# A change to a kernel

A Trainium2 kernel in raw Bass. Each change is traced through the code before it is run; then its result is given, and at the end why.

## The inputs

From the reference program:

~~~python
D_MODEL = 1024
BATCH = 1
SEQ = 512
DEPTH = 1
HEAD_DIM = 64
SWA_Q_HEADS = 8
SWA_KV_HEADS = 2
SWA_WINDOW = 128
FOX_HEADS = 8
BLOCK = 128
ROPE_THETA = 10000.0
N_EXPERTS = 32
TOP_K = 4
D_FF_EXPERT = D_MODEL
SWIGLU_LIMIT = 7.0
SWIGLU_ALPHA = 1.702
EPS = 1e-6
NEG = -1e30
ATTN_SCALE = HEAD_DIM ** -0.5
SWA_Q_W = SWA_Q_HEADS * HEAD_DIM
SWA_KV_W = SWA_KV_HEADS * HEAD_DIM
FOX_W = FOX_HEADS * HEAD_DIM
IN_SPLITS = (SWA_Q_W, SWA_KV_W, SWA_KV_W, FOX_W, FOX_W, FOX_W, FOX_HEADS, 2 * D_MODEL)
IN_W = SWA_Q_W + 2 * SWA_KV_W + 3 * FOX_W + FOX_HEADS + 2 * D_MODEL
kernel_name = "hybrid_swa_sink_fox_moe_block"
_drawn_inputs = setup_inputs
def setup_inputs(seed: int = 0) -> dict:
    key = jax.random.key(seed)
    ks = jax.random.split(key, 24)
    f32 = jnp.float32
    def nrm(k, shape, scale):
        return jax.random.normal(k, shape, f32) * scale
    L = DEPTH
    return {
        "x": nrm(ks[0], (BATCH, SEQ, D_MODEL), 1.0),
        "positions": (jnp.arange(SEQ, dtype=jnp.int32)[None, :]
                      + jax.random.randint(ks[1], (BATCH, 1), 0, 4096, dtype=jnp.int32)),
        "norm1_g": 1.0 + nrm(ks[2], (L, D_MODEL), 0.02),
        "w_in": nrm(ks[3], (L, D_MODEL, IN_W), D_MODEL ** -0.5),
        "b_forget": 3.0 + nrm(ks[4], (L, FOX_HEADS), 0.5),
        "b_gate": nrm(ks[5], (L, 2 * D_MODEL), 0.02),
        "q_norm_swa": 1.0 + nrm(ks[6], (L, HEAD_DIM), 0.02),
        "k_norm_swa": 1.0 + nrm(ks[7], (L, HEAD_DIM), 0.02),
        "sinks": nrm(ks[8], (L, SWA_Q_HEADS), 0.5),
        "q_norm_fox": 1.0 + nrm(ks[9], (L, HEAD_DIM), 0.02),
        "k_norm_fox": 1.0 + nrm(ks[10], (L, HEAD_DIM), 0.02),
        "w_o_swa": nrm(ks[11], (L, SWA_Q_W, D_MODEL), SWA_Q_W ** -0.5),
        "w_o_fox": nrm(ks[12], (L, FOX_W, D_MODEL), FOX_W ** -0.5),
        "w_out": nrm(ks[13], (L, D_MODEL, D_MODEL), D_MODEL ** -0.5),
        "norm2_g": 1.0 + nrm(ks[14], (L, D_MODEL), 0.02),
        "w_router": nrm(ks[15], (L, D_MODEL, N_EXPERTS), D_MODEL ** -0.5),
        "b_router": nrm(ks[16], (L, N_EXPERTS), 0.01),
        "w_gate_up": nrm(ks[17], (L, N_EXPERTS, D_MODEL, 2 * D_FF_EXPERT), D_MODEL ** -0.5),
        "b_gate_up": nrm(ks[18], (L, N_EXPERTS, 2 * D_FF_EXPERT), 0.01),
        "w_down": nrm(ks[19], (L, N_EXPERTS, D_FF_EXPERT, D_MODEL), D_FF_EXPERT ** -0.5),
        "b_down": nrm(ks[20], (L, N_EXPERTS, D_MODEL), 0.01),
    }
def setup_inputs(seed=0):
    import zlib
    import numpy as np
    out = dict(_drawn_inputs(seed))
    spreads = {}
    factors = {'b_gate': 4.408,
     'q_norm_swa': 3.457,
     'k_norm_swa': 3.969,
     'sinks': 31.057,
     'k_norm_fox': 3.563,
     'b_gate_up': 8.0,
     'b_down': 8.0}
    for name, (base, spread) in spreads.items():
        noise = np.random.default_rng([zlib.crc32(name.encode()), seed]).standard_normal(out[name].shape)
        drawn = base * np.exp(spread * noise) if base else spread * noise
        out[name] = __import__('jax').numpy.asarray(drawn.astype(out[name].dtype))
    for name, factor in factors.items():
        out[name] = (out[name] * factor).astype(out[name].dtype)
    return out
~~~

## The kernel

This version passes the check below. Parts that the changes do not touch are left out, as marked.

~~~python
from contextlib import ExitStack
import numpy as np
import concourse.bass as bass
from concourse import mybir
F32 = mybir.dt.float32
F32R = mybir.dt.float32r
BF16 = mybir.dt.bfloat16
I32 = mybir.dt.int32
ALU = mybir.AluOpType
ACT = mybir.ActivationFunctionType
AX = mybir.AxisListType
P = 128
HD = 64
ROPE_THETA = 10000.0
TOP_K = 4
LIMIT = 7.0
ALPHA = 1.702
EPS = 1e-6
NEG = -1e30
SCALE = HD ** -0.5
GW = 256
SLOTS = 96
MAGIC = 12582912.0
TWO_PI = 2.0 * np.pi
# ... lines 25 to 27 left out
def bc(ap, axis, n):
    new = ap.unsqueeze(axis)
    shape = list(new.shape)
    shape[axis] = n
    return new.broadcast_to(shape)
def hybrid_block(nc, x, positions, norm1_g, w_in, b_forget, b_gate, q_norm_swa, k_norm_swa, sinks,
                 q_norm_fox, k_norm_fox, w_o_swa, w_o_fox, w_out, norm2_g, w_router, b_router,
                 w_gate_up, b_gate_up, w_down, b_down, out):
    T, D = x.shape[1:]
    NB, KD = T // P, D // P
    HF = b_forget.shape[1]
    HQ = sinks.shape[1]
    QW, FW = HQ * HD, HF * HD
    KV = (w_in.shape[2] - QW - 3 * FW - HF - 2 * D) // (2 * HD)
    KVW = KV * HD
    QKV = QW + 2 * KVW + 3 * FW
    E, F = w_gate_up.shape[1], w_down.shape[2]
    F2 = 2 * F
    assert (NB, KD, HQ, HF, KV, E, F, QKV) == (4, 8, 8, 8, 2, 32, 1024, 2304)
    KA, VA, QF = QW, QW + KVW, QW + 2 * KVW
    KF, VF = QF + FW, QF + 2 * FW
    FL, GATE = QKV, QKV + HF
    SWA_H, FOX_H = HQ + KV, 2 * HF
    N_QKV, N_GATE, N_O, N_OUT = QKV // GW, 2 * D // GW, D // GW, D // GW
    G_GATE, G_O = N_QKV, N_QKV + N_GATE
    G_OUT = G_O + N_O
    G_END = G_OUT + N_OUT
    MAX_EXTRA = T * TOP_K // SLOTS
    LEVELS = -(-T // SLOTS) - 1
    ITEMS = E + MAX_EXTRA + 1
    N_AT, LAST_AT = 63, 62
# ... lines 59 to 63 left out
    with ExitStack() as ctx:
# ... lines 65 to 67 left out
            def __init__(self, size):
                self.start, self.end = Region.top, Region.top + size
                self.at = self.start
                Region.top = self.end
                assert self.end <= nc.sbuf_usable_end, (self.end, nc.sbuf_usable_end)
            def rewind(self, offset=0):
                self.at = self.start + offset
            def put(self, name, shape, dt=F32):
                size = int(np.prod(shape[1:])) * (2 if dt == BF16 else 4)
                t = nc.alloc_sbuf_tensor_at(name, shape, dt, offset=self.at)
                self.at += (size + 31) // 32 * 32
                assert self.at <= self.end, (name, self.at - self.end)
                return t
        K = 1024
# ... lines 82 to 94 left out
        o_tok = hold.put("o_tok", [P, NB, QW + FW])
# ... lines 96 to 111 left out
        x_tok = xreg.put("x_tok", [P, NB, D])
# ... lines 113 to 122 left out
        oT_h = r1.put("oT_h", [P, KD, T], F32R)
        oT_l = r1.put("oT_l", [P, KD, T], F32R)
# ... lines 125 to 142 left out
        zero_rows = r2.put("zero_rows", [SLOTS, D])
        r2.at -= D * 4
        gu_tok = r2.put("gu_tok", [SLOTS, 2, F // 2])
        c_hi = work.put("c_hi", [P, T], F32R)
# ... lines 147 to 171 left out
        HN = SWA_H + FOX_H
        ident = const.put("ident", [P, P])
# ... lines 174 to 187 left out
        c_rows = const.put("c_rows", [P, T], F32R)
# ... lines 189 to 235 left out
        ps = ctx.enter_context(nc.psum_tensor("ps", [P, 8, 512], F32))
# ... lines 237 to 239 left out
        h2_dram = nc.dram_tensor("h2_dram", (T, D), F32, kind="Internal").ap()
        acc_dram = nc.dram_tensor("acc_dram", (T + SLOTS, D), F32, kind="Internal").ap()
        BIG = 8.0 * T
# ... lines 243 to 249 left out
        def sem(name):
            return ctx.enter_context(nc.semaphore(name))
# ... lines 252 to 263 left out
        split_hi, split_lo = sem("split_hi"), sem("split_lo")
        group_done, group_out = sem("group_done"), sem("group_out")
# ... lines 266 to 268 left out
        lf_ready, c_ps, c_hi_ready, c_ready = sem("lf_ready"), sem("c_ps"), sem("c_hi_ready"), sem("c_ready")
# ... lines 270 to 274 left out
        snk_in, snk_exp, o_out = sem("snk_in"), sem("snk_exp"), sem("o_out")
        oT_ps, oT_hi, oT_ready = sem("oT_ps"), sem("oT_hi"), sem("oT_ready")
# ... lines 277 to 281 left out
        logits_ps, r_shifted, r_exp, picked = sem("logits_ps"), sem("r_shifted"), sem("r_exp"), sem("picked")
        place_ps, gates_ready, gateT_ps, gateT_ready = (sem("place_ps"), sem("gates_ready"), sem("gateT_ps"),
                                                        sem("gateT_ready"))
        bdn_ps, bdn_out, acc_set = sem("bdn_ps"), sem("bdn_out"), sem("acc_set")
        items_ready, zero_ready = sem("items_ready"), sem("zero_ready")
        sel_ready, list_ps, idx_ready, xg_in = sem("sel_ready"), sem("list_ps"), sem("idx_ready"), sem("xg_in")
        xT_ps, xT_ready = sem("xT_ps"), sem("xT_ready")
        gu_used = [sem(f"gu_used{k}") for k in range(KD)]
# ... lines 290 to 300 left out
        def gu_chunk(k):
            return gu_head[:, k, :] if k < 6 else gu_tail[:, k - 6, :]
        def split_columns(chunk):
            return chunk.rearrange("p (a b n) -> p a b n", a=2, b=2)[:, :, 1, :]
        def gu_low(k):
            return split_columns(gu_head_l[:, k, :] if k < 6 else gu_tail_l[:, k - 6, :])
        units = [(c, b, h) for c in range(NB) for b in (0, 1) for h in range(8)]
        NU = len(units)
        QKT = [(s, j) for s in range(4) for j in range((HQ // 2, KV, HF // 2, HF // 2)[s])]
        QKT_BANK = (4, 5, 2, 3)
        def width(n):
            c, fox, _ = units[n]
            return (c + 1) * P if fox else min(c + 1, 2) * P
# ... lines 314 to 347 left out
            def load_gu(e, k):
                src = w_gu_v[e, k] if isinstance(e, int) else w_gu_v[bass.ds(e, 1), k].rearrange("a p n -> (a p) n")
                sp.dma_start(gu_chunk(k), src).then_inc(gu_in[k], 16)
            def load_dn(e, j):
                src = w_dn_v[e, j] if isinstance(e, int) else w_dn_v[bass.ds(e, 1), j].rearrange("a p k n -> (a p) k n")
                sp.dma_start(wdn[:, j, :, :], src).then_inc(dn_in[j], 16)
# ... lines 354 to 393 left out
        def _(pool):
            steps = [0]
            def then(ins):
                steps[0] += 1
                ins.then_inc(pool_step, 1)
                pool.wait_ge(pool_step, steps[0])
# ... lines 400 to 431 left out
            g.tensor_scalar(spare[:, :], tok_f[:, 0:1], float(T), None, ALU.add).then_inc(consts, 1)
            pool.wait_ge(var_ready, 1)
            g.tensor_tensor(rstd[:, 0, :], ssq[:, 0, :], minus_half[:, 0, 0:NB], ALU.pow).then_inc(rstd_ready, 1)
            for c in range(NB):
                pool.wait_ge(hs_var, c + 1)
                g.tensor_tensor(hs_r[:, c, :], hs_sum[:, c, :], minus_half[:, c, :], ALU.pow).then_inc(hs_rstd, 1)
            pool.wait_ge(group_done, G_END)
            g.memset(zero_rows[:, :], 0.0).then_inc(zero_ready, 1)
            pool.wait_ge(var_ready, 2)
            g.tensor_tensor(rstd[:, 1, :], ssq[:, 1, :], minus_half[:, 0, 0:NB], ALU.pow).then_inc(rstd_ready, 1)
            def gather():
                g.indirect_dma_start(out=xg[:, :], out_offset=None, in_=h2_dram[:, :],
                                     in_offset=bass.IndirectOffsetOnAxis(ap=idx_g[:, :], axis=0)).then_inc(xg_in, 16)
            def add_rows(n, column):
                pool.wait_ge(consts, 1)
                pool.wait_ge(y_ready, n + 1)
                g.tensor_copy(idx_s[:, :], idx_all[:, column]).then_inc(idx_s_ready, 1)
                pool.wait_ge(acc_set, 32)
                pool.wait_ge(idx_s_ready, n)
                g.indirect_dma_start(out=acc_dram[:, :],
                                     out_offset=bass.IndirectOffsetOnAxis(ap=idx_s[:, :], axis=0),
                                     in_=ysb[:, :], in_offset=None, compute_op=ALU.add).then_inc(added, 16)
                pool.wait_ge(added, n * 16)
                pool.sem_inc(y_free, 1)
            pool.sem_inc(y_free, 1)
            pool.wait_ge(h2_stored, 16 * NB)
            pool.wait_ge(idx_ready, 1)
            gather()
            pool.wait_ge(idx_ready, 2)
            pool.wait_ge(xT_ps, 1)
            gather()
            pool.wait_ge(items_ready, 1)
            n_items = pool.value_load(items[0:1, N_AT:N_AT + 1], min_val=E, max_val=E + MAX_EXTRA)
            with pool.Fori(1, n_items) as i:
                pool.wait_ge(idx_ready, i + 2)
                pool.wait_ge(xT_ps, i + 1)
                pool.sem_inc(turn, 1)
                gather()
# ... lines 470 to 472 left out
        def _(act):
# ... lines 474 to 478 left out
            for c in range(NB):
                act.wait_ge(x_in[c], 16)
                sc.activation(hn_tok[:, c, :], x_tok[:, c, :], ACT.Square,
                              accum_out=ssq[:, 0, c:c + 1]).then_inc(squared, 1)
            def split_high(g):
                act.wait_ge(stage_in[g % 2], stage_waits[g])
                if g >= 2:
                    act.wait_ge(group_done, g - 1)
                sc.copy(st_h[:, g % 2], st_w[:, g % 2]).then_inc(split_hi, 1)
            split_high(0)
            act.wait_ge(wfl_in, 16)
            act.wait_ge(consts, 1)
            sc.copy(wfl_hl[:, :, 0:32], wfl[:, :, :]).then_inc(wfl_hi, 1)
            split_high(1)
            act.wait_ge(vcol_ready, 1)
            for k in range(KD):
                act.wait_ge(hT_ps, k + 1)
                sc.activation(hT_h[:, k, :], ps[:, k % 4, :], ACT.Identity,
                              scale=vcol[:, k:k + 1]).then_inc(hT_hi, 1)
            for g in range(G_GATE):
                if g >= 1:
                    split_high(g + 1)
                act.wait_ge(group_done, g + 1)
                sc.copy(tok[:, :, g * GW:(g + 1) * GW],
                        ps[:, g % 2 * 2:g % 2 * 2 + 2, :].rearrange("p b (c n) -> p (b c) n", c=2)).then_inc(group_out, 1)
            for g in range(G_GATE, G_O):
                c = g - G_GATE
                split_high(g + 1)
                if c < NB:
                    act.wait_ge(group_out, G_GATE)
                    if c >= 1:
                        act.wait_ge(sq_read, c)
                    sc.activation(sq[:, 0:SWA_H * HD], tok[:, c, 0:SWA_H * HD], ACT.Square)
                    sc.activation(sq[:, SWA_H * HD:], tok[:, c, QF:QF + FOX_H * HD], ACT.Square).then_inc(heads_sq, 1)
                if c == 0:
                    act.wait_ge(ang_ready, 1)
                    sc.activation(sin_t[:, :, :], ang[:, :, :], ACT.Sin)
                    sc.activation(cos_t[:, :, :], ang[:, :, :], ACT.Sin, scale=0.5).then_inc(sin_ready, 1)
                if c == 4:
                    act.wait_ge(fl_abs, 1)
                    sc.activation(fl_a[:, :, :], fl_a[:, :, :], ACT.Exp, scale=-1.0).then_inc(fl_exp, 1)
                    act.wait_ge(fl_exp, 1)
                    sc.activation(fl_a[:, :, :], fl_a[:, :, :], ACT.Ln, bias=1.0).then_inc(fl_ln, 1)
                act.wait_ge(group_done, g + 1)
                for d in (0, 1):
                    j = 2 * c + d
                    ins = sc.activation(gates_T[:, j, :], ps[:, g % 2 * 2 + d, :], ACT.Sigmoid,
                                        bias=vcol[:, 16 + j:17 + j])
                ins.then_inc(group_out, 1)
            split_high(G_O + 1)
            act.wait_ge(c_ps, 1)
            sc.activation(c_hi[:, :], ps[:, 7, :], ACT.Copy, scale=-1.0 / SCALE)
            for r in (0, 64):
                ins = sc.activation(c_rows[r:r + 32, :], ps[r:r + 32, 7, :], ACT.Copy, scale=-1.0 / SCALE)
            ins.then_inc(c_hi_ready, 1)
            for n in range(1, len(QKT), 2):
                s, j = QKT[n]
                act.wait_ge(qkT_ps, n + 1)
                dst, src = (qaT, kaT, qfT, kfT)[s][:, j, :], ps[:, QKT_BANK[n % 4], :]
                scale = 1.0 if s < 2 else g_fx[:, s - 2:s - 1]
                sc.activation(dst, src, ACT.Identity, scale=scale).then_inc(qkT_out[1], 1)
            for n in range(NU):
                act.wait_ge(shift, n + 1)
                if n >= 3:
                    act.wait_ge(pT_ps, n - 2)
                w = width(n)
                sc.activation(p_sb[:, n % 3, 0:w], ps[:, n % 4, 0:w], ACT.Exp, bias=nb[:, n:n + 1],
                              scale=SCALE, accum_out=den[:, n:n + 1]).then_inc(probs, 1)
                if n % 16 == 9:
                    act.wait_ge(snk_in, n // 16 + 1)
                    sc.activation(snk[:, :], snk[:, :], ACT.Exp).then_inc(snk_exp, 1)
            for k in range(KD):
                act.wait_ge(oT_ps, k + 1)
                sc.copy(oT_h[:, k, :], ps[:, k % 4, :]).then_inc(oT_hi, 1)
            for g in range(G_O, G_OUT):
                if g > G_O:
                    split_high(g + 1)
                for j in (2 * (g - G_O), 2 * (g - G_O) + 1):
                    act.wait_ge(m_sum, j + 1)
                    sc.copy(mT_h[:, j, :], merge_s[:, j % 2, :]).then_inc(m_hi, 1)
            def keep_odd(k):
                act.wait_ge(h2T_ps, k + 1)
                sc.activation(h2T[:, k, :], ps[:, 5, :], ACT.Identity,
                              scale=vcol[:, 8 + k:9 + k]).then_inc(h2T_out[1], 1)
            for m in range(N_OUT):
                if m + 1 < N_OUT:
# ... lines 565 to 579 left out
            act.wait_ge(gateT_ps, 1)
            sc.copy(gateT[:, :], ps[:, 5, 0:P]).then_inc(gateT_ready, 1)
            def sigmoid(i, first=False):
                act.wait_ge(g_ready, i + 1)
                if not first:
                    act.wait_ge(gs_ready, i)
                sc.activation(act_s[:, :, :], act_g[:, :, :], ACT.Sigmoid, scale=ALPHA).then_inc(sig_ready, 1)
            def down_high(n, js=range(4)):
                for j in js:
                    act.wait_ge(consts, 1)
                    act.wait_ge(dn_in[j], n * 16)
                    sc.copy(wdn_h[:, j], wdn[:, j]).then_inc(dn_hi, 1)
            def act_high(i):
                act.wait_ge(a_whole, i + 1)
                sc.copy(aT_h[:, :, :], aT[:, :, :]).then_inc(a_hi, 1)
            def gate_up_high(n, ks):
                for k in ks:
                    act.wait_ge(consts, 1)
                    act.wait_ge(gu_in[k], n * 16 + 16)
                    if k < 4:
                        act.wait_ge(gu_used[k + 4], n)
                    else:
                        act.wait_ge(gu_used[k - 4], n + 1)
                    sc.copy(gu_hi[:, k % 4], split_columns(gu_chunk(k))).then_inc(gu_hi_done, 1)
            def rows_high(n):
                act.wait_ge(xT_ready, n + 1)
                sc.copy(xT_h[:, :, :], xT[:, :, :]).then_inc(xT_hi, 1)
            def keep_rows(i):
                act.wait_ge(rows_done, i)
                for half in (0, 1):
                    sc.copy(gu_tok[:, half, :], ps[0:SLOTS, 1 + 2 * half, :]).then_inc(rows_kept, 1)
            def weigh(n, column):
                act.wait_ge(consts, 1)
                act.wait_ge(dn_used[3], n)
                act.wait_ge(y_free, n)
                sc.activation(ysb[:, :].rearrange("p (b n) -> p b n", b=2), ps[0:SLOTS, 4:6, :], ACT.Identity,
                              scale=gate_all[:, column]).then_inc(y_ready, 1)
            act.wait_ge(bdn_out, 8)
            act.dma_start(acc_dram[0:T, :].rearrange("(c p) d -> p c d", p=P), x_tok[:, :, :]).then_inc(acc_set, 16)
            act.wait_ge(zero_ready, 1)
            act.dma_start(acc_dram[T:T + SLOTS, :], zero_rows[:, :]).then_inc(acc_set, 16)
            act.sem_inc(gu_hi_done, KD)
            act.sem_inc(dn_hi, 4)
            rows_high(1)
            sigmoid(0, first=True)
            act.wait_ge(acc_set, 32)
            gate_up_high(1, range(4))
            act_high(0)
            act.wait_ge(items_ready, 1)
            def act_item(i, ahead=True):
                for j in range(4):
                    down_high(i, (j,))
                    gate_up_high(i, (4 + j,))
                keep_rows(i)
                if ahead:
                    rows_high(i + 1)
                    gate_up_high(i + 1, range(4))
                sigmoid(i)
                if ahead:
                    act_high(i)
                weigh(i, bass.ds(i - 1, 1))
# ... lines 641 to 647 left out
        def _(dve):
            v = nc.vector
            steps = [0]
            def then(ins):
                steps[0] += 1
                ins.then_inc(dve_step, 1)
                dve.wait_ge(dve_step, steps[0])
            def split_low(g):
                dve.wait_ge(split_hi, g + 1)
                v.tensor_tensor(st_l[:, g % 2], st_w[:, g % 2], st_h[:, g % 2].bitcast(F32),
                                ALU.subtract).then_inc(split_lo, 1)
# ... lines 659 to 701 left out
            heads_f = [tok[:, c, QF:QF + FOX_H * HD].rearrange("p (h d) -> p h d", d=HD) for c in range(NB)]
            for g in range(G_GATE, G_O):
                c = g - G_GATE
                split_low(g + 1)
                if c < NB:
                    dve.wait_ge(heads_sq, c + 1)
                    v.tensor_reduce(hs_sum[:, c, :], sq[:, :].rearrange("p (h d) -> p h d", d=HD),
# ... lines 709 to 743 left out
                        ins = v.scalar_tensor_tensor(out=lf[:, :, at:at + HF], in0=fl[:, :, :], scalar=0.0,
                                                     in1=fl_a[:, :, :], op0=ALU.min, op1=ALU.subtract)
                    ins.then_inc(lf_ready, 1)
            split_low(G_O + 1)
            dve.wait_ge(c_hi_ready, 1)
            for r in (32, 96):
                ins = v.scalar_tensor_tensor(out=c_rows[r:r + 32, :], in0=ps[r:r + 32, 7, :], scalar=-1.0 / SCALE,
                                             in1=c_hi[r:r + 32, :].bitcast(F32), op0=ALU.mult, op1=ALU.subtract)
            ins.then_inc(c_ready, 1)
            for n in range(0, len(QKT), 2):
                s, j = QKT[n]
                dve.wait_ge(qkT_ps, n + 1)
                dst, src = (qaT, kaT, qfT, kfT)[s][:, j, :], ps[:, QKT_BANK[n % 4], :]
                scale = 1.0 if s < 2 else g_fx[:, s - 2:s - 1]
                v.tensor_scalar(dst, src, scale, None, ALU.mult).then_inc(qkT_out[0], 1)
            def finish_block(u):
                c, b = u // 2, u % 2
                dve.wait_ge(probs, 8 * u + 8)
                sums = den[:, 8 * u:8 * u + 8]
                if b == 0:
                    dve.wait_ge(snk_exp, c + 1)
                    then(v.tensor_tensor(sums, sums, snk[:, :], ALU.add))
                then(v.reciprocal(rden[:, 8 * u:8 * u + 8], sums))
                dve.wait_ge(pv_done, 8 * u + 8)
                v.tensor_tensor(o_tok[:, c, b * QW:(b + 1) * QW].rearrange("p (h d) -> p h d", d=HD),
                                ps[:, 6 + b, :].rearrange("p (h d) -> p h d", d=HD),
                                bc(rden[:, 8 * u:8 * u + 8], 2, HD), ALU.mult).then_inc(o_out, 1)
            for n in range(NU + 5):
                if n < NU:
# ... lines 773 to 781 left out
                if n < NU:
# ... lines 783 to 786 left out
                    else:
                        v.tensor_scalar(nb[:, n:n + 1], mx[:, n:n + 1], -SCALE, None, ALU.mult).then_inc(shift, 1)
                    if b == 0 and h == 7:
                        dve.wait_ge(shift, n + 1)
                        v.tensor_tensor(snk[:, :], sink_bc[:, :], nb[:, n - 7:n + 1], ALU.add).then_inc(snk_in, 1)
                if n >= 12 and (n - 12) % 8 == 0:
                    finish_block((n - 12) // 8)
            for k in range(KD):
                dve.wait_ge(oT_hi, k + 1)
                v.tensor_tensor(oT_l[:, k, :], ps[:, k % 4, :], oT_h[:, k, :].bitcast(F32), ALU.subtract).then_inc(oT_ready, 1)
            def merge_low(j):
                dve.wait_ge(m_hi, j + 1)
                v.tensor_tensor(mT_l[:, j, :], merge_s[:, j % 2, :], mT_h[:, j, :].bitcast(F32),
                                ALU.subtract).then_inc(m_ready, 1)
            for g in range(G_O, G_OUT):
                if g > G_O:
                    split_low(g + 1)
                for d in (0, 1):
                    if d == 0:
                        dve.wait_ge(half_done, g - G_O + 1)
                    else:
                        dve.wait_ge(group_done, g + 1)
# ... lines 809 to 820 left out
            def keep_even(k):
                dve.wait_ge(h2T_ps, k + 1)
                v.tensor_scalar(h2T[:, k, :], ps[:, 4, :], vcol[:, 8 + k:9 + k], None, ALU.mult).then_inc(h2T_out[0], 1)
# ... lines 824 to 875 left out
            def pick(i, first=False):
                if not first:
                    dve.wait_ge(list_ps, i)
                for c in range(NB):
                    ins = v.tensor_scalar(sel[:, c, :], iota_f[:, 0:SLOTS],
                                          slot_tab[:, c, i:i + 1] if isinstance(i, int) else slot_tab[:, c, bass.ds(i, 1)],
                                          None, ALU.is_equal)
                ins.then_inc(sel_ready, 1)
            def index(i, first=False):
                col = slice(i, i + 1) if isinstance(i, int) else bass.ds(i, 1)
                dve.wait_ge(list_ps, i + 1)
                if not first:
                    dve.wait_ge(xg_in, i * 16)
                v.tensor_scalar(idx_g[:, :], list_v[:, 0:1], BIG, float(T - 1), ALU.add, ALU.min)
                v.tensor_scalar(idx_all[:, col], list_v[:, 0:1], BIG, spare[0:SLOTS, :], ALU.add, ALU.min)
                v.tensor_copy(gate_all[:, col], list_v[:, 1:2]).then_inc(idx_ready, 1)
            def move_rows(i, first=False):
                dve.wait_ge(xT_ps, i + 1)
                if not first:
                    dve.wait_ge(gu_used[KD - 1], i)
                v.tensor_tensor(xT[:, :, :], xT_ps_v, bc(vcol[:, 8:8 + KD], 2, SLOTS), ALU.mult).then_inc(xT_ready, 1)
            def rows_low(n):
                dve.wait_ge(xT_hi, n)
                v.tensor_tensor(xT_l[:, :, :], xT[:, :, :], xT_h[:, :, :].bitcast(F32), ALU.subtract).then_inc(xT_split, 1)
            def gate_up_low(n, ks):
                for k in ks:
                    dve.wait_ge(gu_hi_done, n * KD + (k + 1))
                    v.tensor_tensor(gu_low(k), split_columns(gu_chunk(k)), gu_hi[:, k % 4].bitcast(F32),
                                    ALU.subtract).then_inc(gu_split, 1)
            def activate(i, e, first=False, ahead=True):
                at = bgu[:, e, :] if isinstance(e, int) else bgu[:, bass.ds(e, 1), :].rearrange("p a j -> p (a j)")
                if not first:
                    dve.wait_ge(a_ready, i)
                if first:
                    dve.wait_ge(gu_used[KD - 1], 1)
                else:
                    dve.wait_ge(gu_turned, i)
                v.tensor_tensor(act_g[:, :, :], gu_v[:, 0:KD], bc(at[:, 0:KD], 2, SLOTS), ALU.add).then_inc(g_biased, 1)
                v.tensor_tensor(act_u[:, :, :], gu_v[:, KD:2 * KD], bc(at[:, KD:2 * KD], 2, SLOTS), ALU.add).then_inc(gu_out, 1)
                dve.wait_ge(g_biased, i + 1)
                v.tensor_scalar(act_g[:, :, :], act_g[:, :, :], LIMIT, None, ALU.min).then_inc(g_ready, 1)
                dve.wait_ge(gu_out, i + 1)
                v.tensor_scalar(act_u[:, :, :], act_u[:, :, :], LIMIT, -LIMIT, ALU.min, ALU.max).then_inc(u_ready, 1)
                if ahead:
                    rows_low(i + 1)
                    gate_up_low(i + 1, range(4))
                dve.wait_ge(sig_ready, i + 1)
                v.tensor_tensor(act_g[:, :, :], act_g[:, :, :], act_s[:, :, :], ALU.mult).then_inc(gs_ready, 1)
                dve.wait_ge(gs_ready, i + 1)
                dve.wait_ge(u_ready, i + 1)
                if not first:
                    dve.wait_ge(dn_used[3], i)
                v.scalar_tensor_tensor(out=aT[:, :, :], in0=act_u[:, :, :], scalar=1.0, in1=act_g[:, :, :],
                                       op0=ALU.add, op1=ALU.mult).then_inc(a_whole, 1)
                if ahead:
                    dve.wait_ge(a_hi, i + 1)
                    v.tensor_tensor(aT_l[:, :, :], aT[:, :, :], aT_h[:, :, :].bitcast(F32),
                                    ALU.subtract).then_inc(a_ready, 1)
            def down_low(n, js=range(4)):
                for j in js:
                    dve.wait_ge(dn_hi, n * 4 + (j + 1))
                    v.tensor_tensor(wdn_l[:, j], wdn[:, j], wdn_h[:, j].bitcast(F32),
                                    ALU.subtract).then_inc(dn_lo, 1)
            def add_bias(c):
                for m in (2 * c, 2 * c + 1):
                    n0 = m % 2 * 512
                    dve.wait_ge(bdn_ps, m + 1)
                    v.tensor_tensor(x_tok[:, c, n0:n0 + 512], x_tok[:, c, n0:n0 + 512], ps[:, 4 + m % 2, :],
                                    ALU.add).then_inc(bdn_out, 1)
# ... lines 945 to 979 left out
                    add_bias(c + 1)
            dve.sem_inc(gu_split, KD)
            dve.sem_inc(dn_lo, 4)
            move_rows(1)
            activate(0, 0, first=True)
            dve.wait_ge(bdn_out, 8)
            v.memset(need[:, 0:1], 0.0).then_inc(y_ready, 1)
            def dve_item(i, ahead=True):
                e = dve.value_load(items[0:1, bass.ds(i, 1)], min_val=0, max_val=E - 1)
                pick(i + 1)
                for j in range(4):
                    down_low(i, (j,))
                    gate_up_low(i, (4 + j,))
                    if j == 1:
                        index(i + 1)
                move_rows(i + 1)
                activate(i, e, ahead=ahead)
# ... lines 997 to 1001 left out
        def _(pe):
            pe.wait_ge(ident_done, 1)
            pe.wait_ge(rows_in, 64)
            pe.transpose(ps[:, 6, 0:32], vec_rows[:, :], ident[0:32, 0:32]).then_inc(rows_ps, 1)
            for j in range(2 * KD):
                ins = pe.transpose(ps[:, 7, j * E:(j + 1) * E], bgu_rows[:, j * P:(j + 1) * P], ident[0:E, 0:E])
# ... lines 1008 to 1016 left out
            def rows_times_group(dst, xh, xl, wh, wl, waits):
                n = xh.shape[1]
                for k in range(n):
                    if waits:
                        pe.wait_ge(m_ready, k + 1)
                    pe.matmul(dst, xh[:, k], wh[:, k], start=(k == 0), stop=False)
                    pe.matmul(dst, xh[:, k], wl[:, k], start=False, stop=False)
                    ins = pe.matmul(dst, xl[:, k], wh[:, k], start=False, stop=(k == n - 1))
                return ins
            def group_times_rows(dst, wh, wl, xh, xl):
                n = wh.shape[1]
                for k in range(n):
                    pe.matmul(dst, wh[:, k], xh[:, k], start=(k == 0), stop=False)
                    pe.matmul(dst, wh[:, k], xl[:, k], start=False, stop=False)
                    ins = pe.matmul(dst, wl[:, k], xh[:, k], start=False, stop=(k == n - 1))
                return ins
            def token_group(bank, buffer, xh, xl, waits=False):
                for c in range(NB):
                    dst = ps[:, bank + c // 2, c % 2 * GW:(c % 2 + 1) * GW]
                    s = slice(c * P, (c + 1) * P)
                    ins = rows_times_group(dst, xh[:, :, s], xl[:, :, s], st_h[:, buffer], st_l[:, buffer],
                                           waits and c == 0)
                ins.then_inc(group_done, 1)
# ... lines 1040 to 1043 left out
            with pe.Fori(0, G_GATE // 2 - 1) as pair:
                for b in (0, 1):
                    pe.wait_ge(split_lo, pair * 2 + (b + 3))
                    pe.wait_ge(group_out, pair * 2 + (b + 1))
                    token_group(2 * b, b, hT_h, hT_l)
            pe.wait_ge(wfl_ready, 1)
# ... lines 1050 to 1053 left out
            ins.then_inc(flT_ps, 1)
            pe.wait_ge(split_lo, G_GATE)
            pe.wait_ge(group_out, G_GATE - 2)
            token_group(0, 0, hT_h, hT_l)
            pe.wait_ge(flT_ready, 1)
# ... lines 1059 to 1061 left out
            ins.then_inc(fl_ps, 1)
            def gate_group(b):
                for d in (0, 1):
                    s = slice(d * P, (d + 1) * P)
                    ins = group_times_rows(ps[:, 2 * b + d, :], st_h[:, b, :, s], st_l[:, b, :, s], hT_h, hT_l)
                ins.then_inc(group_done, 1)
            with pe.Fori(0, N_GATE // 2) as pair:
                for b in (0, 1):
                    pe.wait_ge(split_lo, pair * 2 + (G_GATE + b + 1))
                    pe.wait_ge(group_out, pair * 2 + (G_GATE + b - 1))
                    gate_group((G_GATE + b) % 2)
            pe.wait_ge(lf_ready, 1)
            pe.wait_ge(bgu_ready, 1)
            for c in range(NB):
                ins = pe.matmul(ps[:, 7, c * P:T], lf[:, c, :], upto[:, 0:T - c * P], start=(c == 0), stop=(c == NB - 1))
            ins.then_inc(c_ps, 1)
            pe.wait_ge(qk_ready, NB)
            pe.wait_ge(group_out, G_O - 1)
            for n, (s, j) in enumerate(QKT):
                if n >= 4:
# ... lines 1082 to 1105 left out
            def unit_transposes(n):
                pe.wait_ge(probs, n + 1)
                if n >= 2:
                    pe.wait_ge(pT_ready, n - 1)
                for kb in range(width(n) // P):
                    ins = pe.transpose(ps[:, 4 + n % 2, kb * P:(kb + 1) * P], p_sb[:, n % 3, kb * P:(kb + 1) * P], ident[:, :])
                ins.then_inc(pT_ps, 1)
            def unit_values(n):
                c, fox, h = units[n]
                u, nk = n // 8, width(n) // P
                pe.wait_ge(pT_ready, n + 1)
                if n % 8 == 0 and u >= 2:
                    pe.wait_ge(o_out, u - 1)
                v0 = VF + h * HD if fox else VA + h // (HQ // KV) * HD
                for kb in range(nk):
                    ins = pe.matmul(ps[:, 6 + fox, h * HD:(h + 1) * HD], pT_sb[:, n % 2, kb * P:(kb + 1) * P],
                                    tok[:, c + 1 - nk + kb, v0:v0 + HD], start=(kb == 0), stop=(kb == nk - 1))
                ins.then_inc(pv_done, 1)
            pe.wait_ge(c_ready, 1)
            pe.wait_ge(group_out, G_O)
            pe.wait_ge(qkT_out[0], (len(QKT) + 1) // 2)
            pe.wait_ge(qkT_out[1], len(QKT) // 2)
# ... lines 1128 to 1131 left out
                    unit_transposes(n - 2)
                if n >= 3:
                    unit_values(n - 3)
            pe.wait_ge(o_out, 2 * NB)
            for k in range(KD):
                if k >= 4:
                    pe.wait_ge(oT_ready, k - 3)
                for c in range(NB):
                    ins = pe.transpose(ps[:, k % 4, c * P:(c + 1) * P], o_tok[:, c, k * P:(k + 1) * P], ident[:, :])
                ins.then_inc(oT_ps, 1)
            pe.wait_ge(oT_ready, KD)
            for g in range(G_O, G_OUT):
                pe.wait_ge(split_lo, g + 1)
                if g >= G_O + 2:
                    pe.wait_ge(m_sum, 2 * (g - G_O - 1))
                for d in (0, 1):
                    s = slice(d * P, (d + 1) * P)
                    for branch in (0, 1):
                        kk = slice(4 * branch, 4 * branch + 4)
                        ins = group_times_rows(ps[:, (g - G_O) % 2 * 4 + 2 * d + branch, :], st_h[:, g % 2, kk, s],
                                               st_l[:, g % 2, kk, s], oT_h[:, kk], oT_l[:, kk])
                    ins.then_inc(group_done if d else half_done, 1)
            def turn_x1(m):
                pe.wait_ge(x1_ready, m + 1)
                for k in (2 * m, 2 * m + 1):
                    if k >= 2:
                        pe.wait_ge(h2T_out[k % 2], k // 2)
                    for c in range(NB):
                        ins = pe.transpose(ps[:, 4 + k % 2, c * P:(c + 1) * P], x_tok[:, c, k * P:(k + 1) * P], ident[:, :])
                    ins.then_inc(h2T_ps, 1)
            def route(m):
                for k in (2 * m, 2 * m + 1):
                    pe.wait_ge(h2T_out[k % 2], k // 2 + 1)
                    for c in range(NB):
                        ins_logits[0] = pe.matmul(ps[:, 6, c * E:(c + 1) * E], h2T[:, k, c * P:(c + 1) * P], w_rt[:, k, :],
                                                  start=(k == 0 and c == 0), stop=(k == KD - 1), skip_group_check=True)
            ins_logits = [None]
            for g in range(G_OUT, G_END):
                pe.wait_ge(split_lo, g + 1)
                if g >= G_OUT + 2:
                    pe.wait_ge(x1_ready, g - G_OUT - 1)
# ... lines 1173 to 1191 left out
            def lists(i, first=False):
                pe.wait_ge(sel_ready, i + 1)
                if not first:
                    pe.wait_ge(idx_ready, i)
                for c in range(NB):
                    rhs = row_tab[:, c, i, :] if isinstance(i, int) else \
                        row_tab[:, c, bass.ds(i, 1), :].rearrange("p a t -> p (a t)")
                    ins = pe.matmul(list_v, sel[:, c, :], rhs, start=(c == 0), stop=(c == NB - 1))
                ins.then_inc(list_ps, 1)
            def turn_rows(i, first=False):
                pe.wait_ge(xg_in, i * 16 + 16)
                if not first:
                    pe.wait_ge(xT_ready, i)
                for k in range(KD):
                    ins = pe.transpose(xT_ps_v[:, k], xg[:, k * P:(k + 1) * P], ident[0:SLOTS, 0:SLOTS])
                ins.then_inc(xT_ps, 1)
            def bias_rows(c):
                pe.wait_ge(gateT_ready, 1)
                pe.wait_ge(b_dn_in, 16 * NB)
                for m in (2 * c, 2 * c + 1):
                    if m >= 2:
                        pe.wait_ge(bdn_out, m - 1)
                    pe.matmul(ps[:, 4 + m % 2, :], gateT[c * E:(c + 1) * E, :],
                              b_dn[c * E:(c + 1) * E, m % 2 * 512:(m % 2 + 1) * 512], start=True, stop=True).then_inc(bdn_ps, 1)
# ... lines 1216 to 1241 left out
            def turn_gate_up(i):
                for half in (0, 1):
                    pe.wait_ge(rows_kept, i * 2)
                    for j in range(4):
                        ins = pe.transpose(gu_v[:, 8 * half + 4 + j], gu_tok[:, half, j * P:(j + 1) * P],
                                           ident[0:SLOTS, 0:SLOTS])
                ins.then_inc(gu_turned, 1)
            def last_down(n):
                pe.wait_ge(a_whole, n)
                pe.wait_ge(y_ready, n)
                for f in range(KD):
                    pe.wait_ge(last_dn_in[f // 2], 16)
                    for half in (0, 1):
                        w = gu_head[:, f // 2, f % 2 * D + half * 512:f % 2 * D + (half + 1) * 512]
                        ins = pe.matmul(ps[0:SLOTS, 4 + half, :], aT[:, f, :], w, start=(f == 0), stop=(f == KD - 1))
                ins.then_inc(dn_used[3], 1)
# ... lines 1258 to 1285 left out
_INS = ["x", "positions", "norm1_g", "w_in", "b_forget", "b_gate", "q_norm_swa", "k_norm_swa", "sinks",
        "q_norm_fox", "k_norm_fox", "w_o_swa", "w_o_fox", "w_out", "norm2_g", "w_router", "b_router",
        "w_gate_up", "b_gate_up", "w_down", "b_down"]
def kernel(**inputs):
# ... lines 1290 to 1294 left out
    for name in _INS:
        a = _np.ascontiguousarray(inputs[name])
        arrays[f"in_{name}_dram"] = a
        args.append(nc.dram_tensor(f"in_{name}_dram", a.shape, mybir.dt.from_np(a.dtype), kind="ExternalInput").ap())
    args.append(nc.dram_tensor("out_0_dram", inputs["x"].shape, F32, kind="ExternalOutput").ap())
# ... lines 1300 to 1303 left out
~~~

## The check

Each version is built for the chip and then run in the instruction-level simulator with its race detector on. The run must end, and the outputs must be finite and agree with the reference within bounds. A version can fail by a data race, a semaphore race, a deadlock, NaN or inf, wrong values, a read of memory that it has not written, or a refusal by the build. The simulator fills memory that was never written with NaN and refuses most reads of bytes that still belong to an earlier tile.

## Change 1, to the kernel above

~~~diff
--- before.py
+++ after.py
@@ -282,7 +282,8 @@
         logits_ps, r_shifted, r_exp, picked = sem("logits_ps"), sem("r_shifted"), sem("r_exp"), sem("picked")
         place_ps, gates_ready, gateT_ps, gateT_ready = (sem("place_ps"), sem("gates_ready"), sem("gateT_ps"),
                                                         sem("gateT_ready"))
-        bdn_ps, bdn_out, acc_set = sem("bdn_ps"), sem("bdn_out"), sem("acc_set")
+        bdn_ps, bdn_out, spare_set = sem("bdn_ps"), sem("bdn_out"), sem("spare_set")
+        acc_set = [sem(f"acc_set{c}") for c in range(NB)]
         items_ready, zero_ready = sem("items_ready"), sem("zero_ready")
         sel_ready, list_ps, idx_ready, xg_in = sem("sel_ready"), sem("list_ps"), sem("idx_ready"), sem("xg_in")
         xT_ps, xT_ready = sem("xT_ps"), sem("xT_ready")
@@ -446,7 +447,7 @@
                 pool.wait_ge(consts, 1)
                 pool.wait_ge(y_ready, n + 1)
                 g.tensor_copy(idx_s[:, :], idx_all[:, column]).then_inc(idx_s_ready, 1)
-                pool.wait_ge(acc_set, 32)
+                pool.wait_ge(spare_set, 16)
                 pool.wait_ge(idx_s_ready, n)
                 g.indirect_dma_start(out=acc_dram[:, :],
                                      out_offset=bass.IndirectOffsetOnAxis(ap=idx_s[:, :], axis=0),
@@ -460,6 +461,9 @@
             pool.wait_ge(idx_ready, 2)
             pool.wait_ge(xT_ps, 1)
             gather()
+            pool.wait_ge(spare_set, 16)
+            for c in range(NB):
+                pool.wait_ge(acc_set[c], 16)
             pool.wait_ge(items_ready, 1)
             n_items = pool.value_load(items[0:1, N_AT:N_AT + 1], min_val=E, max_val=E + MAX_EXTRA)
             with pool.Fori(1, n_items) as i:
@@ -489,12 +493,12 @@
             act.wait_ge(wfl_in, 16)
             act.wait_ge(consts, 1)
             sc.copy(wfl_hl[:, :, 0:32], wfl[:, :, :]).then_inc(wfl_hi, 1)
-            split_high(1)
             act.wait_ge(vcol_ready, 1)
             for k in range(KD):
                 act.wait_ge(hT_ps, k + 1)
                 sc.activation(hT_h[:, k, :], ps[:, k % 4, :], ACT.Identity,
                               scale=vcol[:, k:k + 1]).then_inc(hT_hi, 1)
+            split_high(1)
             for g in range(G_GATE):
                 if g >= 1:
                     split_high(g + 1)
@@ -503,7 +507,14 @@
                         ps[:, g % 2 * 2:g % 2 * 2 + 2, :].rearrange("p b (c n) -> p (b c) n", c=2)).then_inc(group_out, 1)
             for g in range(G_GATE, G_O):
                 c = g - G_GATE
-                split_high(g + 1)
+                if g + 1 < G_O:
+                    split_high(g + 1)
+                else:
+                    act.wait_ge(c_ps, 1)
+                    sc.activation(c_hi[:, :], ps[:, 7, :], ACT.Copy, scale=-1.0 / SCALE)
+                    for r in (0, 64):
+                        ins = sc.activation(c_rows[r:r + 32, :], ps[r:r + 32, 7, :], ACT.Copy, scale=-1.0 / SCALE)
+                    ins.then_inc(c_hi_ready, 1)
                 if c < NB:
                     act.wait_ge(group_out, G_GATE)
                     if c >= 1:
@@ -525,18 +536,14 @@
                     ins = sc.activation(gates_T[:, j, :], ps[:, g % 2 * 2 + d, :], ACT.Sigmoid,
                                         bias=vcol[:, 16 + j:17 + j])
                 ins.then_inc(group_out, 1)
-            split_high(G_O + 1)
-            act.wait_ge(c_ps, 1)
-            sc.activation(c_hi[:, :], ps[:, 7, :], ACT.Copy, scale=-1.0 / SCALE)
-            for r in (0, 64):
-                ins = sc.activation(c_rows[r:r + 32, :], ps[r:r + 32, 7, :], ACT.Copy, scale=-1.0 / SCALE)
-            ins.then_inc(c_hi_ready, 1)
             for n in range(1, len(QKT), 2):
                 s, j = QKT[n]
                 act.wait_ge(qkT_ps, n + 1)
                 dst, src = (qaT, kaT, qfT, kfT)[s][:, j, :], ps[:, QKT_BANK[n % 4], :]
                 scale = 1.0 if s < 2 else g_fx[:, s - 2:s - 1]
                 sc.activation(dst, src, ACT.Identity, scale=scale).then_inc(qkT_out[1], 1)
+            split_high(G_O)
+            split_high(G_O + 1)
             for n in range(NU):
                 act.wait_ge(shift, n + 1)
                 if n >= 3:
@@ -596,10 +603,10 @@
                 for k in ks:
                     act.wait_ge(consts, 1)
                     act.wait_ge(gu_in[k], n * 16 + 16)
-                    if k < 4:
+                    if k >= 4:
+                        act.wait_ge(gu_used[k - 4], n + 1)
+                    elif not (isinstance(n, int) and n == 1):
                         act.wait_ge(gu_used[k + 4], n)
-                    else:
-                        act.wait_ge(gu_used[k - 4], n + 1)
                     sc.copy(gu_hi[:, k % 4], split_columns(gu_chunk(k))).then_inc(gu_hi_done, 1)
             def rows_high(n):
                 act.wait_ge(xT_ready, n + 1)
@@ -614,17 +621,20 @@
                 act.wait_ge(y_free, n)
                 sc.activation(ysb[:, :].rearrange("p (b n) -> p b n", b=2), ps[0:SLOTS, 4:6, :], ACT.Identity,
                               scale=gate_all[:, column]).then_inc(y_ready, 1)
-            act.wait_ge(bdn_out, 8)
-            act.dma_start(acc_dram[0:T, :].rearrange("(c p) d -> p c d", p=P), x_tok[:, :, :]).then_inc(acc_set, 16)
             act.wait_ge(zero_ready, 1)
-            act.dma_start(acc_dram[T:T + SLOTS, :], zero_rows[:, :]).then_inc(acc_set, 16)
+            act.dma_start(acc_dram[T:T + SLOTS, :], zero_rows[:, :]).then_inc(spare_set, 16)
+            for c in range(NB):
+                act.wait_ge(bdn_out, 2 * c + 2)
+                act.dma_start(acc_dram[c * P:(c + 1) * P, :], x_tok[:, c, :]).then_inc(acc_set[c], 16)
             act.sem_inc(gu_hi_done, KD)
             act.sem_inc(dn_hi, 4)
+            for k in range(4):
+                act.wait_ge(acc_set[k], 16)
+                gate_up_high(1, (k,))
             rows_high(1)
             sigmoid(0, first=True)
-            act.wait_ge(acc_set, 32)
-            gate_up_high(1, range(4))
             act_high(0)
+            act.wait_ge(spare_set, 16)
             act.wait_ge(items_ready, 1)
             def act_item(i, ahead=True):
                 for j in range(4):
@@ -702,7 +712,8 @@
             heads_f = [tok[:, c, QF:QF + FOX_H * HD].rearrange("p (h d) -> p h d", d=HD) for c in range(NB)]
             for g in range(G_GATE, G_O):
                 c = g - G_GATE
-                split_low(g + 1)
+                if g + 1 < G_O:
+                    split_low(g + 1)
                 if c < NB:
                     dve.wait_ge(heads_sq, c + 1)
                     v.tensor_reduce(hs_sum[:, c, :], sq[:, :].rearrange("p (h d) -> p h d", d=HD),
@@ -744,7 +755,6 @@
                         ins = v.scalar_tensor_tensor(out=lf[:, :, at:at + HF], in0=fl[:, :, :], scalar=0.0,
                                                      in1=fl_a[:, :, :], op0=ALU.min, op1=ALU.subtract)
                     ins.then_inc(lf_ready, 1)
-            split_low(G_O + 1)
             dve.wait_ge(c_hi_ready, 1)
             for r in (32, 96):
                 ins = v.scalar_tensor_tensor(out=c_rows[r:r + 32, :], in0=ps[r:r + 32, 7, :], scalar=-1.0 / SCALE,
@@ -756,6 +766,8 @@
                 dst, src = (qaT, kaT, qfT, kfT)[s][:, j, :], ps[:, QKT_BANK[n % 4], :]
                 scale = 1.0 if s < 2 else g_fx[:, s - 2:s - 1]
                 v.tensor_scalar(dst, src, scale, None, ALU.mult).then_inc(qkT_out[0], 1)
+            split_low(G_O)
+            split_low(G_O + 1)
             def finish_block(u):
                 c, b = u // 2, u % 2
                 dve.wait_ge(probs, 8 * u + 8)
@@ -918,6 +930,7 @@
                 v.tensor_scalar(act_u[:, :, :], act_u[:, :, :], LIMIT, -LIMIT, ALU.min, ALU.max).then_inc(u_ready, 1)
                 if ahead:
                     rows_low(i + 1)
+                if ahead and not first:
                     gate_up_low(i + 1, range(4))
                 dve.wait_ge(sig_ready, i + 1)
                 v.tensor_tensor(act_g[:, :, :], act_g[:, :, :], act_s[:, :, :], ALU.mult).then_inc(gs_ready, 1)
@@ -980,6 +993,7 @@
                     add_bias(c + 1)
             dve.sem_inc(gu_split, KD)
             dve.sem_inc(dn_lo, 4)
+            gate_up_low(1, range(4))
             move_rows(1)
             activate(0, 0, first=True)
             dve.wait_ge(bdn_out, 8)
@@ -1065,16 +1079,22 @@
                     s = slice(d * P, (d + 1) * P)
                     ins = group_times_rows(ps[:, 2 * b + d, :], st_h[:, b, :, s], st_l[:, b, :, s], hT_h, hT_l)
                 ins.then_inc(group_done, 1)
-            with pe.Fori(0, N_GATE // 2) as pair:
+            with pe.Fori(0, N_GATE // 2 - 1) as pair:
                 for b in (0, 1):
                     pe.wait_ge(split_lo, pair * 2 + (G_GATE + b + 1))
                     pe.wait_ge(group_out, pair * 2 + (G_GATE + b - 1))
                     gate_group((G_GATE + b) % 2)
+            pe.wait_ge(split_lo, G_O - 1)
+            pe.wait_ge(group_out, G_O - 3)
+            gate_group((G_O - 2) % 2)
             pe.wait_ge(lf_ready, 1)
             pe.wait_ge(bgu_ready, 1)
             for c in range(NB):
                 ins = pe.matmul(ps[:, 7, c * P:T], lf[:, c, :], upto[:, 0:T - c * P], start=(c == 0), stop=(c == NB - 1))
             ins.then_inc(c_ps, 1)
+            pe.wait_ge(split_lo, G_O)
+            pe.wait_ge(group_out, G_O - 2)
+            gate_group((G_O - 1) % 2)
             pe.wait_ge(qk_ready, NB)
             pe.wait_ge(group_out, G_O - 1)
             for n, (s, j) in enumerate(QKT):
@@ -1132,14 +1152,14 @@
                     unit_transposes(n - 2)
                 if n >= 3:
                     unit_values(n - 3)
-            pe.wait_ge(o_out, 2 * NB)
             for k in range(KD):
+                if k % 4 == 0:
+                    pe.wait_ge(o_out, 2 * NB - 1 + k // 4)
                 if k >= 4:
                     pe.wait_ge(oT_ready, k - 3)
                 for c in range(NB):
                     ins = pe.transpose(ps[:, k % 4, c * P:(c + 1) * P], o_tok[:, c, k * P:(k + 1) * P], ident[:, :])
                 ins.then_inc(oT_ps, 1)
-            pe.wait_ge(oT_ready, KD)
             for g in range(G_O, G_OUT):
                 pe.wait_ge(split_lo, g + 1)
                 if g >= G_O + 2:
@@ -1148,6 +1168,8 @@
                     s = slice(d * P, (d + 1) * P)
                     for branch in (0, 1):
                         kk = slice(4 * branch, 4 * branch + 4)
+                        if g == G_O and d == 0:
+                            pe.wait_ge(oT_ready, 4 * branch + 4)
                         ins = group_times_rows(ps[:, (g - G_O) % 2 * 4 + 2 * d + branch, :], st_h[:, g % 2, kk, s],
                                                st_l[:, g % 2, kk, s], oT_h[:, kk], oT_l[:, kk])
                     ins.then_inc(group_done if d else half_done, 1)
~~~

### Trace

1. Hunks in order.
 - Semaphores: `acc_set` becomes a list of four, and `spare_set` is new.
 - Pool: `add_rows` waits on `spare_set`; the four `acc_set[c]` waits move ahead of the item loop.
 - Scalar: `split_high(1)` moves behind the `hT_h` loop.
 - Scalar: the last gate trip does the `c_hi`/`c_rows` copies (bank 7) in place of `split_high(17)`; splits 17 and 18 move behind the QKT copies.
 - Scalar: `gate_up_high` drops one wait for n = 1; the `acc_dram` store is cut into four; the first expert's high parts follow chunk by chunk.
 - Vector: `split_low(17)` and `(18)` move behind QKT; `gate_up_low(1, range(4))` moves ahead of `move_rows(1)`.
 - Tensor: the gate loop loses its last pair, written out around the `c_ps` matmuls.
 - Tensor: the `o_out` wait is split by k, the `oT_ready, KD` wait is removed, and new `oT_ready` waits sit inside the g = 17 group.

2. Constants: G_GATE = 2304/256 = 9, N_GATE = 8, G_O = 17, G_OUT = 21, KD = 8, NB = 4.

3. Pool and `acc_dram`. Could an accumulate land before its rows are stored? The four waits on 16 and the one on `spare_set` stand before `n_items`, and the printed item loop starts after them. The call sites of `add_rows` are left out at 470 to 472, which is after those waits. Each semaphore gets one DMA of 16, so 16 means fully landed. This closes on `pool.wait_ge(acc_set[c], 16)`.

4. Stores from `x_tok`. Block c is issued after `bdn_out` reaches 2c+2, and `add_bias(c)` increments for m = 2c and 2c+1. For c = 0 the wait is 2; for c = 3 it is 8. Each store therefore reads a finished block. `zero_rows` shares bytes with `gu_tok`; its first overwrite is `keep_rows` in `act_item`, behind the printed `act.wait_ge(spare_set, 16)` on the same engine.

5. `gate_up_high(1, (k,))` behind `acc_set[k]`: `gu_hi[:, k]` is 1024 fp32 columns, the size of one `x_tok` block. Whether the two line up rests on lines left out. The dropped `gu_used[k + 4]` wait guarded the previous item's high parts; item 0 makes none, as `act.sem_inc(gu_hi_done, KD)` stands in for them.

6. Can `gate_up_low(1)` before `move_rows(1)` hang? It needs `gu_hi_done` 9 to 12, hence `gu_in[k]` at 32, hence the loads of expert 1. `move_rows(1)` itself waits for `gu_used[7]` at 1, so item 0's use of the chunks cannot depend on it. The loader's waits are left out; no cycle shows in the printed lines.

7. `split_high(1)` after the `hT_h` loop: a hang would need the Vector engine to do `split_low(1)` before it frees the transposed banks. Those lines (659 to 701) are left out, so this stays undecided.

8. Gate loop. Three pairs cover g = 9 to 14. The written-out g = 15 waits `split_lo` 16 and `group_out` 14, which is what pair 3, b = 0 gave. The g = 16 call waits 17 and 15, as b = 1 gave. Buffers are 1 then 0, with banks 2,3 then 0,1. The `c_ps` matmuls write bank 7, which is apart from both. Scalar at g = 16 waits `c_ps` and then `group_done` 17; PE issues them in that order, so there is no cycle.

9. Splits 17 and 18: `split_high(17)` waits `group_done` 16 and `split_high(18)` waits 17, both reached before QKT ends. The orders of `split_hi` and `split_lo` are unchanged. PE first needs `split_lo` 18 at g = 17, so the counts agree.

10. Split `o_out` wait. For k = 0 to 3 the wait is 7; for k = 4 to 7 it is 8. `finish_block(6)` is c = 3, b = 0 and makes the count 7, so columns 0 to 511 are complete. The last block, u = 7, writes columns 512 onward and reads bank 7, while the early transposes use banks 0 to 3. PE had waited for all 64 `probs`, so the score banks are free. This one closes.

11. The removed `pe.wait_ge(oT_ready, KD)`. Does anything now keep the g = 17 matmuls off the transposes still in PSUM? Transposes go to `ps[:, k % 4, ...]`:
 - k = 0, 1, 2, 3 use banks 0, 1, 2, 3.
 - k = 4 waits `oT_ready` 1 and refills bank 0.
 - k = 5, 6, 7 wait 2, 3, 4 and refill banks 1, 2, 3.

12. Readers of the refilled bank 0: `sc.copy(oT_h[:, k, :], ps[:, k % 4, :])` with k = 4, and then the Vector `v.tensor_tensor(oT_l[:, k, :], ps[:, k % 4, :], ...)`, which raises `oT_ready` to 5. Bank 0 is free only at 5.

13. Writer: g = 17, d = 0, branch 0 has destination bank (17 − 17) % 2 * 4 + 0 + 0 = 0. Its waits are `split_lo` 18, met long before, and the new `pe.wait_ge(oT_ready, 4 * branch + 4)`, which is 4. The transpose of k = 7 already waited for that same 4, so the new wait adds nothing. The `m_sum` wait applies only from g = 19. The operand `oT_h[:, 0:4]` is covered by 4, but the destination is not.

14. Could issue order help? After the k = 7 transposes PE goes straight into a `start=True` matmul on bank 0. The Scalar copy of k = 4 need only have been issued, and the Vector subtraction of k = 4 comes after the step that made the count 4. No semaphore orders that subtraction before the matmul. The Trainium skill's PSUM page says two engines on one bank and quadrant collide, with wrong reads, and that the hardware does not arbitrate.

15. Branch 1 waits for 8 before it writes bank 1, and d = 1 (banks 2, 3) follows it, so these close. Only bank 0 is exposed, over twelve 512-column matmuls against the pending k = 4 reads.

16. Weighing: steps 5, 6 and 7 rest partly on unseen lines. Step 13 is settled by printed lines: the unordered pair exists on every schedule, and a race detector should name it before any wrong sum reaches the output check. The forecast is a data race on PSUM bank 0 between the first g = 17 matmul and the reads of the k = 4 transpose.

Verdict before the run: it fails with a data race (chance of passing: 4 in 100).

### Result

The version failed with a data race.

~~~text
PsumBankConflict: PSUM bank conflict (core 0): PE WRITE(ps) and the earlier Activation READ(ps) both use PSUM bank 0, partitions 0-31, and nothing orders them: the earlier instruction is Activation instruction #156 and engine PE is only synchronized with Activation instructions through #155.
Prior Instruction I-1010 : ACT TensorCopy wait:S[oT_ps]>=5 out=[dt.float32r@oT_h_77_set+2048:[[4096, 128], [1, 512]]] in=[dt.float32@ps_set:[[4096, 128], [1, 512]]]  update:S[oT_hi]++1
Current Instruction I-4198 :  PE Matmult wait:S[oT_ready]>=4 out=[dt.float32@ps_set:[[4096, 128], [1, 512]]] in=[dt.float32r@oT_h_77_set:[[4096, 128], [1, 512]], dt.float32r@st_h_50_set+2048:[[4096, 128], [1, 128]]] start_tensor_calc=True stop_tensor_calc=False tile_size=(128, 128) tile_position=(0, 0) 
~~~

## Trying a fix

Steps 12 to 14 found it: ACT I-1010, waiting `oT_ps` 5, is the k = 4 copy from bank 0; PE I-4198, waiting `oT_ready` 4, is branch 0's first matmul. The repair must count the k = 4 subtraction, so 5; branch 1 keeps 8.

~~~diff
--- before.py
+++ after.py
@@ -1170,5 +1170,5 @@
                         kk = slice(4 * branch, 4 * branch + 4)
                         if g == G_O and d == 0:
-                            pe.wait_ge(oT_ready, 4 * branch + 4)
+                            pe.wait_ge(oT_ready, 3 * branch + 5)
                         ins = group_times_rows(ps[:, (g - G_O) % 2 * 4 + 2 * d + branch, :], st_h[:, g % 2, kk, s],
                                                st_l[:, g % 2, kk, s], oT_h[:, kk], oT_l[:, kk])
~~~

At 5 the Vector subtraction of k = 4 is complete, and it waited for `oT_hi` 5, so both readers of bank 0 precede the matmul. Branch 1 still waits for 8, covering banks 1 to 3. The k = 4 transposes precede the wait on PE, so no cycle arises. The remaining risk is a later fault in the reordered first-expert splits or `acc_dram` stores, whose region layout and loader waits are left out. Chance of passing: 83 in 100.

The patched version passed the check.

The pass confirms that a count of 5 at branch 0 orders both k = 4 reads of bank 0 before the first g = 17 matmul; the patched version was not run on a chip. The patch cures the fault and keeps the change: branch 0 gives up its overlap with the k = 4 reads, but can still run beside the reads of k = 5 to 7. The printed lines show no second place to mend.

## Why change 1 failed

The deciding rule, in the message and on the Trainium skill's PSUM page, is that two engines on one bank and quadrant must be ordered; a count that covers a matmul's operands need not cover its destination. Before the change, `pe.wait_ge(oT_ready, KD)` covered both. That page measured hardware errors and wrong reads for overlapping accesses, so on a chip the same overlap could raise an error and give wrong sums.

The trace in hindsight. The forecast was right. Step 13 decided it: the new wait equals the 4 that the k = 7 transpose already required, so bank 0 is unprotected. One phrase in step 14 is too strong: the copy of k = 4 "need only have been issued". Count 4 follows from the copies and subtractions of k = 0 to 3, so nothing requires even the issue of that copy; the message's #155 agrees. Step 8's 16/14 and 17/15 for the written-out gate groups and step 15's twelve matmuls hold on recount. Steps 5, 6 and 7 rested partly on left-out lines. The patched version keeps those edits, and its pass shows that they raise no fault for this input in the simulator; it does not show whether `gu_hi[:, k]` lines up with an `x_tok` block.

To carry over. When a full wait before a matmul group is split to match its operands, recount it for the destination bank too: with banks reused as k % 4, the last reader of bank 0 is k = 4, not k = 0.
